# A change to a kernel

A Trainium2 kernel in raw Bass. Each change is traced through the code before it is run; then its result is given, and at the end why.

## The inputs

From the reference program:

~~~python
D_MODEL = 1024
BATCH = 1
SEQ = 256
DEPTH = 2
DEC_BATCH = 8
DEC_SEQ = 1
PAST_LEN = 2048
PAGE_SIZE = 128
HD_A = 64
H_A = D_MODEL // HD_A
D_A = H_A * HD_A
W_LORA = 64
A_LORA = 64
G_LORA = 128
A_COLS = 3 * D_A + W_LORA + A_LORA + G_LORA
RWKV_GN_EPS = 6.4e-4
HD_B = 128
H_B = D_MODEL // HD_B
D_B = H_B * HD_B
CONV_W = 4
GDN_CHUNK = 64
B_COLS = 4 * D_B + 2 * H_B
IN_COLS = A_COLS + B_COLS + 2 * D_MODEL
D_FF = 2816
N_SUB = 3
FFN_RES = 0.5
RMS_EPS = 1e-6
kernel_name = 'hybrid_rwkv7_gdn_macaron_decoder_step'
_drawn_inputs = setup_inputs
def setup_inputs(seed: int = 0) -> dict:
    key = jax.random.key(seed)
    ks = jax.random.split(key, 40)
    f32 = jnp.float32
    def nrm(k, shape, s):
        return jax.random.normal(k, shape, f32) * s
    def uni(k, shape, lo, hi):
        return jax.random.uniform(k, shape, f32, minval=lo, maxval=hi)
    return {
        'x_prompt': nrm(ks[0], (BATCH, SEQ, D_MODEL), 1.0),
        'x_sample': nrm(ks[1], (DEC_BATCH, DEC_SEQ, D_MODEL), 1.0),
        'c_prompt': nrm(ks[2], (BATCH, D_MODEL), 1.0),
        'c_sample': nrm(ks[3], (DEC_BATCH, D_MODEL), 1.0),
        'state_rwkv_shift': nrm(ks[4], (DEPTH, DEC_BATCH, A_COLS), 1.0),
        'state_rwkv_wkv': nrm(ks[5], (DEPTH, DEC_BATCH, H_A, HD_A, HD_A), 0.1),
        'state_gdn_conv': nrm(ks[6], (DEPTH, DEC_BATCH, CONV_W - 1, 3 * D_B), 0.5),
        'state_gdn_ssm': nrm(ks[7], (DEPTH, DEC_BATCH, H_B, HD_B, HD_B), 0.05),
        'w_ada': nrm(ks[8], (DEPTH, D_MODEL, 3 * N_SUB * D_MODEL), 0.5 * D_MODEL ** -0.5),
        'b_ada': nrm(ks[9], (DEPTH, 3 * N_SUB * D_MODEL), 0.02),
        'norm_pre': 1.0 + nrm(ks[10], (DEPTH, N_SUB, D_MODEL), 0.1),
        'norm_post': 1.0 + nrm(ks[11], (DEPTH, N_SUB, D_MODEL), 0.1),
        'ffn_up': nrm(ks[12], (DEPTH, 2, D_MODEL, 2 * D_FF), D_MODEL ** -0.5),
        'ffn_down': nrm(ks[13], (DEPTH, 2, D_FF, D_MODEL), D_FF ** -0.5),
        'w_in': nrm(ks[14], (DEPTH, D_MODEL, IN_COLS), D_MODEL ** -0.5),
        'w_out': nrm(ks[15], (DEPTH, D_MODEL, D_MODEL), D_MODEL ** -0.5),
        'rwkv_mu': uni(ks[16], (DEPTH, A_COLS), 0.0, 1.0),
        'rwkv_w0': uni(ks[17], (DEPTH, D_A), -6.0, -1.0),
        'rwkv_w2': nrm(ks[18], (DEPTH, W_LORA, D_A), 0.5 * W_LORA ** -0.5),
        'rwkv_a0': nrm(ks[19], (DEPTH, D_A), 0.1),
        'rwkv_a2': nrm(ks[20], (DEPTH, A_LORA, D_A), A_LORA ** -0.5),
        'rwkv_g2': nrm(ks[21], (DEPTH, G_LORA, D_A), G_LORA ** -0.5),
        'rwkv_k_k': 0.85 + nrm(ks[22], (DEPTH, D_A), 0.05),
        'rwkv_k_a': 1.0 + nrm(ks[23], (DEPTH, D_A), 0.05),
        'rwkv_r_k': nrm(ks[24], (DEPTH, H_A, HD_A), 0.1),
        'rwkv_ln_w': 1.0 + nrm(ks[25], (DEPTH, D_A), 0.1),
        'rwkv_ln_b': nrm(ks[26], (DEPTH, D_A), 0.02),
        'gdn_conv': nrm(ks[27], (DEPTH, CONV_W, 3 * D_B), CONV_W ** -0.5),
        'gdn_a_log': jnp.log(uni(ks[28], (DEPTH, H_B), 1.0, 16.0)),
        'gdn_dt_bias': jnp.log(jnp.expm1(uni(ks[29], (DEPTH, H_B), 0.001, 0.1))),
        'gdn_norm_w': 1.0 + nrm(ks[30], (DEPTH, HD_B), 0.1),
    }
def setup_inputs(seed=0):
    import zlib
    import numpy as np
    out = dict(_drawn_inputs(seed))
    spreads = {}
    factors = {'rwkv_ln_b': 8.0}
    for name, (base, spread) in spreads.items():
        noise = np.random.default_rng([zlib.crc32(name.encode()), seed]).standard_normal(out[name].shape)
        drawn = base * np.exp(spread * noise) if base else spread * noise
        out[name] = __import__('jax').numpy.asarray(drawn.astype(out[name].dtype))
    for name, factor in factors.items():
        out[name] = (out[name] * factor).astype(out[name].dtype)
    return out
~~~

## The kernel

This version passes the check below. Parts that the changes do not touch are left out, as marked.

~~~python
import itertools
from contextlib import ExitStack
import concourse.bass as bass
from concourse import mybir
F32, F32R = mybir.dt.float32, mybir.dt.float32r
ALU = mybir.AluOpType
ACT = mybir.ActivationFunctionType
AX_X = mybir.AxisListType.X
P = 128
DEPTH, D = 2, 1024
NT = D // P
NPR, NS = 256, 8
T = NPR + NS
C = 64
NC = NPR // C
NROW = NS + 1
H_A, HD_A = 16, 64
H_B, HD_B = 8, 128
# ... lines 19 to 21 left out
Q_TILES = Q_COLS // P
# ... lines 23 to 41 left out
UNITS = 16
HALVES = (slice(0, 64), slice(64, 128))
LN_EXP, SILU_TANH, SIGMOID = "natural_log_exp_and_others", "silu_and_others", "sigmoid_and_others"
TURNS = 76
PREP0, CONV0, SEQ0, MOUT, LAST_AT = 5, 28, 42, 54, 55
# ... lines 47 to 50 left out
class Signal:
    def __init__(self, sem, step=1):
        self.sem, self.step = sem, step
# ... lines 54 to 58 left out
    def one(self):
        self.posted += 1
        return self.step
    def all(self):
        return self.nth(self.posted)
    def next(self, eng, n=1):
        self.taken[id(eng)] = self.taken.get(id(eng), 0) + n
        return self.at(self.taken[id(eng)])
    def at(self, n):
        return self.nth(self.base + n)
    def nth(self, n):
        assert n > 0
        return self.step * n
def ffn_pieces(l, i_ffn, turn):
    if l or turn >= (FT + 6, ADA_LATE * (ADA_UNITS + 1))[i_ffn]:
        return 0
    return 2 if i_ffn == 0 and turn in (1, 3) else 1
def ffn_units(l, i_ffn, turn):
    first = sum(ffn_pieces(l, i_ffn, t) for t in range(turn))
    return sum(n % (ADA_UNITS + 1) < ADA_UNITS for n in range(first, first + ffn_pieces(l, i_ffn, turn)))
# ... lines 79 to 81 left out
TILES = [("in", 24), ("in", 25)]
TILES += [("in", b + j) for j in range(NT) for b in (NT, 0, 2 * NT)]
TILES += [("in", A_TILES + b + n) for n in range(H_B) for b in (0, NT, 2 * NT)]
# ... lines 85 to 92 stand in the diff
    for l in range(DEPTH):
        units = ada_units(0, ADA_FIRST, ADA_FFN) if l == 0 else []
        for t in range(FT):
# ... lines 96 to 104 left out
        if l + 1 < DEPTH:
            units += ada_units(l + 1, 0, ADA_FFN)
        first, piece = len(plan), 0
        for t in range(TURNS):
            plan += [(l, *k) for k in TILES[t:t + 1] if t > 1] or [(l, *k) for k in TILES[0:2] if t == 0]
# ... lines 110 to 123 left out
def ring_slots(plan, in_mixing):
    ended, count = [-1] * RING, [0] * RING
    slot, before, nth_load = [], [], []
# ... lines 127 to 139 left out
def build(nc, I, O):
    ctx = ExitStack()
    with ctx:
# ... lines 143 to 150 left out
        def signal(name, step=1):
            s = Signal(ctx.enter_context(nc.semaphore(name)), step)
            signals.append(s)
            return s
# ... lines 155 to 159 left out
        masks = sb("masks", 2, 64)
        level = sb("level", 2, 32)
# ... lines 162 to 166 left out
        xT = sb("xT", NT, T)
# ... lines 168 to 174 left out
        QK, HI_AT, ZG, WORK = A_TILES * T, A_TILES * T + Q_TILES * (T + 3), 15384, 21720
# ... lines 176 to 190 left out
        qk = part(big, QK, Q_TILES, T + 3)
# ... lines 192 to 213 left out
        last = part(big, ZG + 4160, 6, P)
        unit_rs_t = part(big, ZG + 5696, 2, T)
        g_lt = part(big, WORK, UNITS, C)
        g_at = part(big, WORK + 1024, UNITS, C)
        g_kbe = part(big, WORK + 2048, 2, H_B, HD_B)
# ... lines 219 to 243 left out
        g_states = (part(big, 20 * T, H_B, HD_B), part(big, 12 * T, H_B, HD_B))
# ... lines 245 to 257 left out
        rs = sb("rs", T)
        pcol = sb("pcol", 3 * P)
        ncol = sb("ncol", NT + A_TILES)
        modv = sb("modv", ADA_TILES, NROW)
        mod_a = sb("mod_a", 3 * NT, NROW)
# ... lines 263 to 272 left out
        ends = svx[:, 0:498]
# ... lines 274 to 293 left out
        banks = [ctx.enter_context(nc.psum_tensor(f"bank{n}", [P, 512], F32)) for n in range(8)]
# ... lines 295 to 301 left out
        lin_done = signal("lin_done")
        hi_ready = signal("hi_ready")
# ... lines 304 to 310 stand in the diff
        edge_tr = signal("edge_tr")
        c_ready = signal("c_ready")
# ... lines 313 to 315 left out
        pool_done = signal("pool_done")
        ada_evicted = signal("ada_evicted")
        ada_sum = signal("ada_sum")
        ada_taken = signal("ada_taken")
        sq_ready = signal("sq_ready")
        ss_done = signal("ss_done")
        rs_ready = signal("rs_ready")
        scaled = signal("scaled")
# ... lines 324 to 332 left out
        st_out = signal("st_out", 16)
# ... lines 334 to 361 left out
        gw_pe = signal("gw_pe")
# ... lines 363 to 397 left out
        lora_in, g2_in = signal("lora_in", 16), signal("g2_in", 16)
# ... lines 399 to 409 left out
        ends_taken = signal("ends_taken")
# ... lines 411 to 436 left out
        act_chain = signal("act_chain")
        dve_chain = signal("dve_chain")
# ... lines 439 to 441 left out
        def bm(ap, n):
            return ap.unsqueeze(1).to_broadcast([ap.shape[0], n, ap.shape[1]])
# ... lines 444 to 462 left out
        def gather(act, run):
# ... lines 464 to 470 left out
            for rows, cols, part_of in blocks():
                act.dma_start(lt_blocks[part_of, :, :].rearrange("u s t -> s u t"), lt[rows, :, cols]).then_inc(block_in.sem, block_in.one())
# ... lines 473 to 551 left out
        def invert_dve(dve, run, s):
# ... lines 553 to 555 left out
            if s % 2 == 0:
                by = level[:, n - 4, :].rearrange("p (a t) -> p a t", t=1 << n).unsqueeze(1).to_broadcast([P, UNITS, 32 >> n, 1 << n])
                dve.tensor_tensor(level_cols(x_b, n, 0), level_bank(2, n), by, ALU.mult).then_inc(inv_x.sem, inv_x.one())
# ... lines 559 to 566 left out
            dve.scalar_tensor_tensor(into, level_bank(3, 4), upper[:, n - 4:n - 3], tt_1, ALU.mult, ALU.add).then_inc(inv_t.sem, inv_t.one())
# ... lines 568 to 574 left out
        slot, before, nth_load = ring_slots(plan, in_mixing)
        where = {key: n for n, key in enumerate(plan)}
# ... lines 577 to 584 left out
        def loaded(eng, n):
            eng.wait_ge(w_in_slot[slot[n]].sem, w_in_slot[slot[n]].nth(nth_load[n]))
# ... lines 587 to 593 left out
        def low(dve, m):
            n, (kt, cols) = where[splits[m]], tile_size(*splits[m][1:])
            size = kt * cols
            dve.wait_ge(hi_ready.sem, hi_ready.nth(m + 1))
# ... lines 598 to 603 left out
        with nc.Block() as block:
            @block.sync
            def _(sp):
                sp.dma_start(c_rows[0:8, :], I["c_prompt"].rearrange("b (j f) -> (b j) f", f=P)).then_inc(c_in.sem, c_in.one())
                sp.dma_start(c_rows[8:72, :], I["c_sample"].rearrange("b (j f) -> (b j) f", f=P)).then_inc(c_in.sem, c_in.one())
                sp.dma_start(x_rows[:, :, :], I["x_prompt"][0].rearrange("(a p) f -> p a f", p=P)).then_inc(x_in.sem, x_in.one())
                sp.dma_start(xs_rows[0:64, :], I["x_sample"].rearrange("b a (j f) -> (b a j) f", f=P)).then_inc(x_in.sem, x_in.one())
            @block.gpsimd
            def _(pool):
# ... lines 613 to 618 left out
                pool.affine_select(out=ident[:, :], in_=ident[:, :], pattern=[[-1, P]], base=0, channel_multiplier=1,
                                   compare_op=ALU.not_equal, fill=1.0).then_inc(pool_done.sem, pool_done.one())
# ... lines 621 to 625 left out
                pool.memset(mean_all[:, :], 1.0 / D).then_inc(pool_done.sem, pool_done.one())
# ... lines 627 to 649 left out
                pool.memset(level[64:128, 0, 0:1], -1.0).then_inc(pool_done.sem, pool_done.one())
            @block.tensor
            def _(pe):
                pe.wait_ge(pool_done.sem, pool_done.nth(1))
# ... lines 654 to 664 left out
            def _(dve):
                dve.wait_ge(pool_done.sem, pool_done.nth(1))
                dve.tensor_tensor(ident64[:, :], ident[:, 0:64], ident[:, 64:128], ALU.add)
                dve.memset(q_decay[:, :], 0.0)
                dve.memset(ysel[:, :], 0.0).then_inc(dve_chain.sem, dve_chain.one())
                dve.wait_ge(dve_chain.sem, dve_chain.all())
                for g in range(4):
# ... lines 672 to 675 left out
                    dve.tensor_copy(ysel[q, NS * g:NS * g + NS], ident[q, 32 * g:32 * g + NS]).then_inc(dve_chain.sem, dve_chain.one())
                    dve.wait_ge(dve_chain.sem, dve_chain.all())
# ... lines 678 to 681 left out
            def _(sp):
                def k_tiles(w, m, c0, n):
                    return w[m, :, c0:c0 + n].rearrange("(k p) n -> p k n", p=P)
                def load(n):
# ... lines 686 to 688 left out
                    if before[n] >= 0:
                        sp.wait_ge(lin_done.sem, lin_done.nth(before[n] + 1))
# ... lines 691 to 695 left out
                    elif kind in ("up0", "up1"):
                        src = k_tiles(I["ffn_up"][:, int(kind[2])], m, (t % 2) * D_FF + t // 2 * P, P)
                    elif kind in ("down0", "down1"):
                        k0, o = DOWN[t % 3][0], t // 3
                        src = I["ffn_down"][m, int(kind[4])][k0 * P:(k0 + kt) * P, o * P:(o + 1) * P].rearrange(
                            "(k p) n -> p k n", p=P)
                    elif kind == "out":
                        src = k_tiles(I["w_out"], m, P * t, P)
# ... lines 704 to 709 stand in the diff
                        sp.wait_ge(lin_done.sem, done((lora_layer, "down0", 3 * NT - 1)))
# ... lines 711 to 716 stand in the diff
                def _(pe):
                    def mm(out, lhsT, rhs, start=True, stop=True):
                        return pe.matmul(out, lhsT, rhs, start=start, stop=stop)
                    def weights(key):
                        m, n = split_no[key], where[key]
                        kt, cols = tile_size(*key[1:])
                        pe.wait_ge(lo_ready.sem, lo_ready.nth(m + 1))
# ... lines 724 to 743 left out
                    def ada_piece():
                        b, u = divmod(next(pe_piece), ADA_UNITS + 1)
                        if u == ADA_UNITS:
                            pe.wait_ge(ada_evicted.sem, ada_evicted.nth(b + 1))
# ... lines 748 to 752 left out
                        if u == 0 and b:
                            pe.wait_ge(ada_taken.sem, ada_taken.nth(b))
# ... lines 755 to 778 left out
                    def ffn(i_ffn):
                        for t in range(FT):
# ... lines 781 to 788 left out
                            if i_ffn == 1 and t % 2 and t // 2 < H_B:
                                n = t // 2
                                rows, e = slice(32 * (n % 4), 32 * (n % 4) + NS), n // 4
# ... lines 792 to 811 left out
                        if l == 0:
                            pe.wait_ge(ada_taken.sem, ada_taken.nth((ADA_FFN, ADA_MIX + ADA_FFN)[i_ffn]))
                        mean_square()
                    out_base = (0, NT + PROJ + NT)
                    if l == 0:
                        pe.wait_ge(sel_ready.sem, sel_ready.next(pe))
                        pe.wait_ge(pool_done.sem, pool_done.nth(2))
# ... lines 819 to 840 left out
                    def loras(s):
                        if s == 0:
                            pe.wait_ge(lora_x.sem, lora_x.next(pe))
                            pe.wait_ge(lora_in.sem, lora_in.nth(2 * (l + 1)))
# ... lines 845 to 940 left out
                    def samples(s):
# ... lines 942 to 966 left out
                        if s == 10:
                            pe.wait_ge(ys_ready.sem, ys_ready.next(pe))
                            if l == 0:
                                pe.wait_ge(ada_taken.sem, ada_taken.nth(ADA_MIX + ADA_FFN - ADA_LATE))
                            else:
                                pe.wait_ge(ada_taken.sem, ada_taken.nth(len(ada)))
# ... lines 973 to 978 left out
                        if s == 12:
                            pe.wait_ge(s_act.sem, s_act.at(3))
                            mm(banks[7][:, 64:128], ones_half[:, :], rs[:, 0:64]).then_inc(s_pe.sem, s_pe.one())
# ... lines 982 to 987 left out
                    def row_scalars():
                        pe.wait_ge(rows_ready.sem, rows_ready.next(pe))
                        pe.wait_ge(ends_taken.sem, ends_taken.at(1))
# ... lines 991 to 1000 left out
                    def group_norm(j, s):
# ... lines 1002 to 1008 left out
                            mm(out[:, 0:NPR], centre[:, :], pa[:, j, 0:NPR]).then_inc(gn_mean.sem, gn_mean.one())
                        if s == 1:
# ... lines 1011 to 1017 stand in the diff
                            mm(banks[4][:, NPR:2 * NPR], lora_g2[j], pa[:, 25, 0:NPR]).then_inc(gn_gate.sem, gn_gate.one())
                    def head(n, s):
# ... lines 1020 to 1027 left out
                        if s == 1:
# ... lines 1029 to 1033 left out
                            for c in range(NC):
                                hf, cp = HALVES[c % 2], c // 2
# ... lines 1036 to 1040 left out
                            else:
                                pe.wait_ge(ends_taken.sem, ends_taken.at(1))
# ... lines 1043 to 1047 left out
                    for t in range(TURNS):
# ... lines 1049 to 1060 left out
                        if t == LAST_AT:
# ... lines 1062 to 1072 left out
                        if t - SAMP0 < 7:
                            samples(t - SAMP0)
                        ada_pieces(mix_pieces(l, t))
# ... lines 1076 to 1086 stand in the diff
                                pe.wait_ge(sg_taken.sem, sg_taken.at(1))
                            if 2 * cp + g == 2:
                                pe.wait_ge(qk_taken.sem, qk_taken.at(1))
                            for n in range(4 * g, 4 * g + 4):
                                for hf in HALVES:
                                    i = mm(banks[(4, 5, 6, 0)[2 * cp + g]][hf, (n % 4) * P:(n % 4 + 1) * P],
                                           g_lt[hf, 2 * n + cp, :], g_bv(hf, cp, n))
                            i.then_inc(gw_pe.sem, gw_pe.one())
                    def attend(c):
                        hf, cp = HALVES[c % 2], c // 2
                        for n in range(H_B):
                            vn = g_vn[hf, n, :] if c else g_bv(hf, 0, n)
                            i = mm(banks[5 + n // 4][:, (n % 4) * P:(n % 4 + 1) * P], g_kd(hf, cp, n), vn)
# ... lines 1100 to 1111 stand in the diff
                        for n in range(H_B):
                            g, e = n % 4, n // 4
                            rows = slice(32 * g, 32 * g + NS)
                            mm(banks[3][rows, e * P:(e + 1) * P], qk[:, 16 + n, 259:267], ident[:, :])
                            i = mm(banks[3][rows, 256 + e * P:256 + (e + 1) * P], qk[:, 8 + n, 259:267], ident[:, :])
# ... lines 1117 to 1124 left out
                    def post_sum(c):
# ... lines 1126 to 1128 left out
                        elif c < NC:
# ... lines 1130 to 1136 left out
                    for c in range(1, NC):
# ... lines 1138 to 1142 left out
                        hf, cp = HALVES[c % 2], c // 2
# ... lines 1144 to 1169 left out
                def _(act):
                    def row_load(dst, src):
                        act.dma_start(dst, src).then_inc(rows_in.sem, rows_in.one())
                    def tiles(ap):
                        return ap.rearrange("(j f) -> j f", f=P)
                    def load_parameters(m):
# ... lines 1176 to 1192 left out
                        act.dma_start(O["sample_gdn_conv"][m, :, 0:2, :], I["state_gdn_conv"][m, :, 1:3, :]).then_inc(st_out.sem, st_out.one())
                    def ada_piece():
# ... lines 1195 to 1199 left out
                        elif u == ADA_UNITS:
                            act.wait_ge(ada_sum.sem, ada_sum.nth(b + 1))
                            act.copy(modv[:, 4 * ada[b][1]:4 * ada[b][1] + 4, :],
                                     banks[7][:, 256:256 + 4 * NROW].rearrange("p (m r) -> p m r", m=4)).then_inc(ada_taken.sem, ada_taken.one())
# ... lines 1204 to 1211 left out
                    def square_input(start=False):
                        for j in range(NT):
                            if j == 0 or not start:
                                act.wait_ge(x_ready.sem, x_ready.next(act))
                            act.activation(h[:, j, :], xT[:, j, :], ACT.Square).then_inc(sq_ready.sem, sq_ready.one())
# ... lines 1217 to 1223 stand in the diff
                            if j:
                                act.wait_ge(act_chain.sem, before_it)
                                act.copy(hi[:, j - 1, :], h[:, j - 1, :]).then_inc(cut_ready.sem, cut_ready.one())
                            before_it = affine
                    def normalise(bank=7):
                        act.wait_ge(ss_done.sem, ss_done.next(act))
                        rsqrt(rs[:, :], banks[bank][:, 0:T], 1.0, 0).then_inc(rs_ready.sem, rs_ready.one())
                        act.wait_ge(rs_ready.sem, rs_ready.all())
                    def leave(o, bank, key, sub, square, scale=1.0):
                        act.wait_ge(lin_done.sem, done((l, *key)))
                        act.activation(square, bank[:, 0:T], ACT.Square, scale=scale).then_inc(sq_ready.sem, sq_ready.one())
                        act.activation(y[:, o, 0:NPR], bank[:, 0:NPR], ACT.Copy, scale=mod_g[:, NT * sub + o, 0:1])
                        act.copy(y[:, o, NPR:T], bank[:, NPR:T]).then_inc(out_taken.sem, out_taken.one())
                    def ffn(i_ffn):
                        enter(2 * i_ffn, hi_ffn)
                        act.preload_act_table_set(SILU_TANH)
                        for t in range(FT):
# ... lines 1241 to 1251 left out
                            if i_ffn == 1 and l + 1 < DEPTH and t == 2:
# ... lines 1253 to 1265 left out
                    if l == 0:
                        act.preload_act_table_set(SILU_TANH)
                        load_parameters(0)
                        act.wait_ge(pool_done.sem, pool_done.nth(2))
# ... lines 1270 to 1275 stand in the diff
                            act.copy(xT[:, j:j + 4, a * P:(a + 1) * P], banks[n][:, :].rearrange("p (j t) -> p j t", j=4))
                        act.copy(xT[:, :, NPR:T], banks[5][:, 0:64].rearrange("p (b j) -> p j b", j=NT)).then_inc(x_ready.sem, x_ready.one())
                        square_input(True)
# ... lines 1279 to 1287 stand in the diff
                    for m in range(0 if l else 2):
                        high(act, m)
# ... lines 1290 to 1294 left out
                    def dense(t):
                        k, (kind, i) = t, TILES[t]
# ... lines 1297 to 1303 left out
                        elif k < A_TILES + Q_TILES:
                            if k == A_TILES:
                                act.wait_ge(pads.sem, pads.next(act))
                            act.copy(qk[:, i - A_TILES, 3:T + 3], src)
                            o = act.copy(ends_q[:, :, i - A_TILES], bank[:, NPR - 3:T])
                        elif kind == "ab":
                            o = act.copy(abr[0:8, i, :], bank[0:8, 0:T])
                        elif i < NT:
                            o = act.copy(zs[:, i, :], src)
                        else:
                            if i == NT:
# ... lines 1315 to 1320 stand in the diff
                        for j in (2 * s, 2 * s + 1):
                            for g, bias in enumerate((w0, a0)):
                                act.wait_ge(lora_done.sem, lora_done.at(2 * j + g + 1))
                                act.activation(qk[:, NT * g + j, 3:T + 3], banks[2 + 2 * (j % 2) + g][:, 0:T], ACT.Sigmoid,
# ... lines 1325 to 1350 left out
                    def conv_tap(m):
# ... lines 1352 to 1357 left out
                        act.activation(conv_acc[m], qk[:, i, 0:NPR], ACT.Copy, scale=convw[:, 0, i:i + 1]).then_inc(conv_tapped.sem, conv_tapped.one())
                    def conv_silu(m):
                        i = NT * (m % 3) + m // 3
                        act.wait_ge(conv_ready.sem, conv_ready.at(m + 1))
                        act.activation(qk[:, i, 3:NPR + 3], conv_acc[m], ACT.Silu).then_inc(conv_done.sem, conv_done.one())
# ... lines 1363 to 1372 left out
                    def last_state():
# ... lines 1374 to 1376 left out
                        for g in range(2):
                            act.dma_start(O["prompt_rwkv_wkv"][l, 0].rearrange("(j g) v k -> g v j k", g=2)[g],
                                          ws_a[64 * g:64 * g + 64, :, :]).then_inc(st_out.sem, st_out.one())
                        act.dma_start(pa[:, 2 * NT:3 * NT, 0:P], I["rwkv_g2"][l].rearrange("p (j f) -> p j f", f=P)).then_inc(g2_in.sem, g2_in.one())
                    def ends_out():
                        act.wait_ge(ends_tr.sem, ends_tr.next(act))
                        act.wait_ge(mo_taken.sem, mo_taken.at(1))
# ... lines 1384 to 1401 stand in the diff
                            act.wait_ge(samp_silu.sem, samp_silu.next(act))
                        else:
                            act.wait_ge(unit_ss.sem, unit_ss.at(n))
                        act.activation(unit_t, qk[:, n:n + NT + 1:NT, 3:T + 3], ACT.Square).then_inc(unit_sq.sem, unit_sq.one())
# ... lines 1406 to 1414 left out
                    def rows(s):
# ... lines 1416 to 1463 left out
                    def samples(s):
# ... lines 1465 to 1478 left out
                        if s == 11:
                            act.wait_ge(s_pe.sem, s_pe.at(4))
                            act.activation(rs[:, 0:64], banks[7][:, 0:64], ACT.Square).then_inc(s_act.sem, s_act.one())
                        if s == 12:
                            act.wait_ge(s_pe.sem, s_pe.at(5))
                            rsqrt(rs[:, 64:128], banks[7][:, 64:128], 1.0 / HD_A, 2).then_inc(s_act.sem, s_act.one())
# ... lines 1485 to 1493 left out
                    for t in range(TURNS):
# ... lines 1495 to 1530 left out
                        if t == CONV0 + Q_TILES:
                            act.wait_ge(samp_conv.sem, samp_conv.next(act))
                            act.activation(qk[:, :, NPR + 3:T + 3], convs, ACT.Silu).then_inc(samp_silu.sem, samp_silu.one())
# ... lines 1534 to 1558 left out
                    act.wait_ge(lin_done.sem, done((l, *TILES[PROJ - 1])))
# ... lines 1560 to 1566 left out
                    act.wait_ge(inv_t.sem, inv_t.at(6))
                    see_state(0)
                    see_state(1)
# ... lines 1570 to 1576 stand in the diff
                        if c and c < NC:
                            act.wait_ge(post_ss.sem, post_ss.at(c))
                        act.activation(post_t[c][1], src, ACT.Square).then_inc(post_sq.sem, post_sq.one())
                        return act.copy(y[:, :, post_cols[c]], src)
                    def post_scale(c):
                        act.wait_ge(post_ss.sem, post_ss.at(c + 1))
                        if c and c < NC:
                            act.wait_ge(scaled.sem, scaled.at(2 * NT + c))
                        bank = banks[3 if c < NC else 1][:, 0:512 if c < NC else 64]
                        rsqrt(post_t[c][0], bank.rearrange("p (n t) -> p n t", n=H_B), 1.0 / HD_B, 0).then_inc(post_rs.sem, post_rs.one())
                    def post_cut(c):
                        act.wait_ge(scaled.sem, scaled.next(act))
# ... lines 1589 to 1610 left out
                    act.dma_start(O["prompt_gdn_ssm"][l, 0].rearrange("h k v -> k h v"), g_states[(NC - 1) % 2][:, :, :]).then_inc(st_out.sem, st_out.one())
                    act.wait_ge(merged.sem, merged.at(NC + 1))
                    load_samples(samp_both, sa_in)
                    def state_piece(t):
                        n, even = t // 2 - 1, t % 2 == 0
                        if t and even and n < H_B:
                            act.wait_ge(s2_done.sem, s2_done.at(n + 1))
                            act.dma_start(sample_state(O["sample_gdn_ssm"][l], n), gs_kept[n % 3]).then_inc(gk_out[n % 3].sem, gk_out[n % 3].one())
# ... lines 1619 to 1637 left out
                    act.wait_ge(st_out.sem, st_out.all())
                @block.vector
                def _(dve):
                    def tt(out, a, b, op=ALU.mult):
                        return dve.tensor_tensor(out, a, b, op)
                    def stt(out, a, s, b, op0, op1):
                        return dve.scalar_tensor_tensor(out, a, s, b, op0, op1)
                    def take_parameters():
# ... lines 1646 to 1653 left out
                        dve.tensor_scalar(ncol[:, 0:NT], k_a, -1.0, 1.0, ALU.mult, ALU.add)
                        dve.tensor_scalar(ncol[:, NT:NT + A_TILES], mu, -1.0, 1.0, ALU.mult, ALU.add)
                        tt(shp[:, :, :], shp[:, :, :], bc(mu, NS)).then_inc(dve_chain.sem, dve_chain.one())
                        dve.wait_ge(dve_chain.sem, dve_chain.all())
                    def conditioning(first, last):
                        dve.wait_ge(ada_taken.sem, ada_taken.nth(ada.index((l, last - 1)) + 1))
                        m = slice(4 * first, 4 * last)
                        tt(modv[:, m, :], modv[:, m, :], bc(bada[:, m], NROW), ALU.add).then_inc(dve_chain.sem, dve_chain.one())
                        dve.wait_ge(dve_chain.sem, dve_chain.all())
                    def scales(s):
                        sub, m = slice(NT * s, NT * (s + 1)), 3 * NT * s
                        stt(mod_a[:, sub, :], modv[:, m + NT:m + 2 * NT, :], 1.0, bc(npre[:, sub], NROW), ALU.add, ALU.mult).then_inc(dve_chain.sem, dve_chain.one())
                        dve.wait_ge(dve_chain.sem, dve_chain.all())
                    def gate_of(s):
                        sub, m = slice(NT * s, NT * (s + 1)), 3 * NT * s
# ... lines 1669 to 1684 stand in the diff
                                tt(h_lo[:, n, :], h[:, n, :], hi[:, n, :].bitcast(F32), ALU.subtract).then_inc(h_ready.sem, h_ready.one())
                    def sub_out(s):
                        dve.wait_ge(out_taken.sem, out_taken.at((NT, NT + PROJ + NT, NT + PROJ + 2 * NT)[s]))
                        ys = y[:, :, NPR:T]
                        tt(ys, ys, mod_g[:, NT * s:NT * (s + 1), 1:NROW]).then_inc(dve_chain.sem, dve_chain.one())
                        dve.wait_ge(dve_chain.sem, dve_chain.all())
                        dve.wait_ge(rs_ready.sem, rs_ready.next(dve))
                        for j in range(NT + 1):
                            if j < NT:
                                tt(y[:, j, :], y[:, j, :], rs[:, :]).then_inc(dve_chain.sem, dve_chain.one())
                                normed = dve_chain.all()
                            if j:
                                dve.wait_ge(dve_chain.sem, before_it)
                                tt(xT[:, j - 1, :], xT[:, j - 1, :], y[:, j - 1, :], ALU.add).then_inc(x_ready.sem, x_ready.one())
                            before_it = normed
                    def next_layer():
                        dve.wait_ge(ada_taken.sem, ada_taken.nth(ada.index((l + 1, ADA_FFN - 1)) + 1))
                        m = slice(0, 4 * ADA_FFN)
                        tt(modv[:, m, :], modv[:, m, :], bc(bada[:, m], NROW), ALU.add).then_inc(dve_chain.sem, dve_chain.one())
                        dve.wait_ge(dve_chain.sem, dve_chain.all())
# ... lines 1705 to 1707 left out
                    def ffn(i_ffn):
                        sub_in(2 * i_ffn, hi_ffn)
                        for t in range(FT):
# ... lines 1711 to 1718 left out
                            tt(hid, hid, banks[2 + t % 2][:, 0:T]).then_inc(dve_chain.sem, dve_chain.one())
                            dve.wait_ge(dve_chain.sem, dve_chain.all())
                            dve.tensor_copy(hid_hi[:, t, :], hid).then_inc(dve_chain.sem, dve_chain.one())
                            dve.wait_ge(dve_chain.sem, dve_chain.all())
# ... lines 1723 to 1731 left out
                        if i_ffn == 1 and l + 1 < DEPTH:
                            take_parameters()
# ... lines 1734 to 1739 stand in the diff
                    for m in range(0 if l else 2):
                        low(dve, m)
                    ffn(0)
# ... lines 1743 to 1749 stand in the diff
                        for n in range(2):
                            i = dve.tensor_scalar(upper[:, n:n + 1], upper[:, n:n + 1], 0.5 ** (4 + n), 1.0, ALU.mult, ALU.add)
                        i.then_inc(dve_chain.sem, dve_chain.one())
                        dve.wait_ge(dve_chain.sem, dve_chain.all())
                    def settle(i):
                        i.then_inc(dve_chain.sem, dve_chain.one())
                        dve.wait_ge(dve_chain.sem, dve_chain.all())
                    def dense(t):
                        k, (kind, i) = t, TILES[t]
                        ahead(dve, low, (l, kind, i))
                        if k < A_TILES:
                            dve.wait_ge(out_taken.sem, out_taken.at(NT + k + 1))
                            stt(pa[:, i, 1:NPR], banks[k % 2][:, 0:NPR - 1], mu[:, i:i + 1], pa[:, i, 1:NPR], ALU.mult,
# ... lines 1763 to 1767 left out
                    def prep(j, s):
                        r, k, v = (pa[:, NT * n + j, 0:NPR] for n in range(3))
                        if s == 0:
# ... lines 1771 to 1774 left out
                            dve.tensor_tensor_scan(gc_i, carry[:, 0:NPR], sw[j], 0.0, ALU.mult, ALU.add).then_inc(scanned.sem, scanned.one())
# ... lines 1776 to 1839 left out
                    def rows(s):
# ... lines 1841 to 1852 left out
                        if s == 1:
                            dve.wait_ge(gdn_rows_a.sem, gdn_rows_a.next(dve))
                            dve.wait_ge(ends_taken.sem, ends_taken.at(1))
                            dve.memset(banks[5][:, 64:72], 0.0)
                            dve.tensor_copy(q_decay[0:8, NS:2 * NS], row[6][:, NPR:T])
                            stt(row[7], row[6], -1.0, row[1], ALU.mult, ALU.mult).then_inc(rows_ready.sem, rows_ready.one())
# ... lines 1859 to 1870 left out
                    def head(n, s):
                        if s == 0:
# ... lines 1873 to 1877 left out
                            for c in range(NC):
                                hf, cp = HALVES[c % 2], c // 2
# ... lines 1880 to 2034 left out
                    for c in range(NC):
                        hf, cp = HALVES[c % 2], c // 2
# ... lines 2037 to 2166 left out
~~~

## The check

Each version is built for the chip and then run in the instruction-level simulator with its race detector on. The run must end, and the outputs must be finite and agree with the reference within bounds. A version can fail by a data race, a semaphore race, a deadlock, NaN or inf, wrong values, a read of memory that it has not written, or a refusal by the build. The simulator fills memory that was never written with NaN and refuses most reads of bytes that still belong to an earlier tile.

## Change 1, to the kernel above

~~~diff
--- before.py
+++ after.py
@@ -85,8 +85,8 @@
 TILES += [("ab", 0), ("ab", 1)] + [("zg", n) for n in range(3 * NT)]
 def mix_pieces(l, turn):
     if l == 0:
-        return 1 if turn < 75 else 0
-    return 1 if turn % 2 == 0 or turn in (1, 3) else 0
+        return 1 if turn != 1 else 0
+    return 1 if turn % 2 == 0 or turn in (3, 5) else 0
 def weight_plan():
     plan = ada_units(0, 0, ADA_FIRST)
     in_mixing = set()
@@ -304,7 +304,7 @@
         lo_ready = signal("lo_ready")
         lora_done = signal("lora_done")
         rows_in = signal("rows_in", 16)
-        masks_in = signal("masks_in", 16)
+        side_out = signal("side_out", 16)
         tr_done = signal("tr_done")
         cols_ready = signal("cols_ready")
         x_ready = signal("x_ready")
@@ -704,6 +704,18 @@
                     else:
                         src = k_tiles(I["w_in"], m, {"in": 0, "ab": AB_COL, "zg": Z_COL}[kind] + cols * t, cols)
                     sp.dma_start(ring[:, slot[n], 0:kt * cols].rearrange("p (k n) -> p k n", k=kt), src).then_inc(into.sem, into.one())
+                def ends(m):
+                    sp.wait_ge(ends_taken.sem, ends_taken.nth(m + 1))
+                    for dst, rows, n in ((O["prompt_rwkv_shift"][m].rearrange("b (j f) -> (b j) f", f=P), 26, 0),
+                                         (O["sample_rwkv_shift"][m, 0:4].rearrange("b (j f) -> (b j) f", f=P), 104, 1),
+                                         (O["sample_rwkv_shift"][m, 4:8].rearrange("b (j f) -> (b j) f", f=P), 104, 2),
+                                         (O["prompt_gdn_conv"][m, 0].rearrange("i (j f) -> (i j) f", f=P), 72, 3)):
+                        sp.dma_start(dst, last[0:rows, n, :]).then_inc(side_out.sem, side_out.one())
+                    for n in range(2):
+                        for b in range(4):
+                            sp.dma_start(O["sample_gdn_conv"][m, 4 * n + b, 2].rearrange("(j f) -> j f", f=P),
+                                         last[24 * b:24 * b + 24, 4 + n, :]).then_inc(side_out.sem, side_out.one())
+                ends_layer = 0
                 lora_layer = 0
                 for n in sorted(range(len(plan)), key=lambda n: before[n]):
                     if lora_layer < DEPTH and before[n] >= where[(lora_layer, "down0", 3 * NT - 1)]:
@@ -711,6 +723,9 @@
                         for name, rows in (("w2", HALVES[0]), ("a2", HALVES[1])):
                             sp.dma_start(lora_w2a2[rows, :], I["rwkv_" + name][lora_layer]).then_inc(lora_in.sem, lora_in.one())
                         lora_layer += 1
+                    if ends_layer < DEPTH and before[n] >= where[(ends_layer, *TILES[LAST_AT + 2])]:
+                        ends(ends_layer)
+                        ends_layer += 1
                     load(n)
             for l in range(DEPTH):
                 @block.tensor
@@ -1011,7 +1026,7 @@
                             pe.wait_ge(gn_sq.sem, gn_sq.at(j + 1))
                             mm(out[:, NPR:2 * NPR], ones_half[:, :], gn_square).then_inc(gn_sum.sem, gn_sum.one())
                             if j == 0:
-                                pe.wait_ge(g2_in.sem, g2_in.next(pe))
+                                pe.wait_ge(g2_in.sem, g2_in.nth(3 + l))
                             else:
                                 pe.wait_ge(gn_out.sem, gn_out.at(j))
                             pe.wait_ge(gdn_dve.sem, gdn_dve.at(min(H_B, GN0 + j - HEAD0)))
@@ -1076,11 +1091,13 @@
                     pe.wait_ge(inv_t.sem, inv_t.at(6))
                     pe.wait_ge(inv_c.sem, inv_c.at(3))
                     pe.wait_ge(out_taken.sem, out_taken.at(NT + PROJ))
-                    for c in range(1, NC):
-                        hf, cp = HALVES[c % 2], c // 2
+                    for chunks in ((1, 2), (3,)):
                         for n in range(H_B):
-                            i = mm(banks[c][:, n * C:(n + 1) * C], g_kbe[hf, cp, n, :], g_lt[hf, 2 * n + cp, :])
-                        i.then_inc(gw_pe.sem, gw_pe.one())
+                            for c in chunks:
+                                hf, cp = HALVES[c % 2], c // 2
+                                i = mm(banks[c][:, n * C:(n + 1) * C], g_kbe[hf, cp, n, :], g_lt[hf, 2 * n + cp, :])
+                                if n == H_B - 1:
+                                    i.then_inc(gw_pe.sem, gw_pe.one())
                     for cp in range(2):
                         for g in range(2):
                             if 2 * cp + g == 1:
@@ -1100,12 +1117,12 @@
                         i.then_inc(gc_sp.sem, gc_sp.one())
                         if c:
                             pe.wait_ge(gc_yc.sem, gc_yc.at(c))
+                        y_c = [banks[4][:, n * C:(n + 1) * C] for n in range(H_B)]
+                        for n in range(H_B if c else 0):
+                            mm(y_c[n], g_states[(c - 1) % 2][:, n, :], qk[:, n, 3 + c * C:3 + (c + 1) * C], n == 0, False)
                         for n in range(H_B):
                             vn = g_vn[hf, n, :] if c else g_bv(hf, 0, n)
-                            out = banks[4][:, n * C:(n + 1) * C]
-                            if c:
-                                mm(out, g_states[(c - 1) % 2][:, n, :], qk[:, n, 3 + c * C:3 + (c + 1) * C], True, False)
-                            i = mm(out, vn, g_at[hf, 2 * n + cp, :], c == 0, True)
+                            i = mm(y_c[n], vn, g_at[hf, 2 * n + cp, :], c == 0, c == 0 or n == H_B - 1)
                         i.then_inc(gc_y.sem, gc_y.one())
                     def sample_rows():
                         pe.wait_ge(zeroed.sem, zeroed.next(pe))
@@ -1217,7 +1234,10 @@
                     def enter(sub, hi):
                         for j in range(NT + 1):
                             if j < NT:
-                                act.wait_ge(scaled.sem, scaled.next(act))
+                                if l or sub:
+                                    act.wait_ge(scaled.sem, scaled.next(act))
+                                elif j == 0:
+                                    act.wait_ge(scaled.sem, scaled.next(act, NT))
                                 act.activation(h[:, j, 0:NPR], h[:, j, 0:NPR], ACT.Identity, bias=modv[:, 3 * NT * sub + j, 0:1],
                                                scale=mod_a[:, NT * sub + j, 0:1]).then_inc(act_chain.sem, act_chain.one())
                                 affine = act_chain.all()
@@ -1270,6 +1290,9 @@
                         act.wait_ge(edge_tr.sem, edge_tr.nth(1))
                         act.activation(c32[:, :, 0:NROW], banks[6][:, 0:72].rearrange("p (r j) -> p j r", j=NT), ACT.Silu).then_inc(c_ready.sem, c_ready.one())
                         act.preload_act_table_set(LN_EXP)
+                        act.wait_ge(pool_done.sem, pool_done.nth(3))
+                        act.dma_start(masks[64:128, :, :], masks[0:64, :, :]).then_inc(g2_in.sem, g2_in.one())
+                        act.dma_start(level[64:128, :, :], level[0:64, :, :]).then_inc(g2_in.sem, g2_in.one())
                         act.wait_ge(edge_tr.sem, edge_tr.nth(2))
                         for n in range(4):
                             a, j = n // 2, 4 * (n % 2)
@@ -1279,9 +1302,6 @@
                         ada_pieces(ADA_UNITS)
                         normalise(0)
                         ada_pieces(ADA_FIRST * (ADA_UNITS + 1) - ADA_UNITS)
-                        act.wait_ge(pool_done.sem, pool_done.nth(3))
-                        act.dma_start(masks[64:128, :, :], masks[0:64, :, :]).then_inc(masks_in.sem, masks_in.one())
-                        act.dma_start(level[64:128, :, :], level[0:64, :, :]).then_inc(masks_in.sem, masks_in.one())
                     else:
                         square_input()
                         normalise()
@@ -1315,6 +1335,7 @@
                                 act.wait_ge(y_done.sem, y_done.at(NC))
                             if i == NT + 7:
                                 act.wait_ge(st_out.sem, st_out.all())
+                                act.wait_ge(side_out.sem, side_out.nth(12 * (l + 1)))
                             o = act.copy(gates[:, i - NT, :], src)
                         o.then_inc(out_taken.sem, out_taken.one())
                     def loras(s):
@@ -1384,18 +1405,6 @@
                         for n, (_, count) in enumerate(LAST):
                             i = act.copy(last[0:count, n, :], banks[5 + n // 4][0:count, (n % 4) * P:(n % 4 + 1) * P])
                         i.then_inc(ends_taken.sem, ends_taken.one())
-                        act.wait_ge(ends_taken.sem, ends_taken.all())
-                        LO = ((O["prompt_rwkv_shift"][l].rearrange("b (j f) -> (b j) f", f=P), 26, 0),
-                              (O["sample_rwkv_shift"][l, 0:4].rearrange("b (j f) -> (b j) f", f=P), 104, 1),
-                              (O["sample_rwkv_shift"][l, 4:8].rearrange("b (j f) -> (b j) f", f=P), 104, 2),
-                              (O["prompt_gdn_conv"][l, 0].rearrange("i (j f) -> (i j) f", f=P), 72, 3))
-                        for dst, rows, n in LO:
-                            act.dma_start(dst, last[0:rows, n, :]).then_inc(st_out.sem, st_out.one())
-                        for n in range(2):
-                            for b in range(4):
-                                act.dma_start(
-                                    O["sample_gdn_conv"][l, 4 * n + b, 2].rearrange("(j f) -> j f", f=P),
-                                    last[24 * b:24 * b + 24, 4 + n, :]).then_inc(st_out.sem, st_out.one())
                     def unit_square(n):
                         if n == 0:
                             act.wait_ge(conv_done.sem, conv_done.at(Q_TILES))
@@ -1570,7 +1579,7 @@
                     act.wait_ge(s_pe.sem, s_pe.at(3))
                     see_state(2)
                     for c in range(1, NC):
-                        act.wait_ge(gw_pe.sem, gw_pe.at(c))
+                        act.wait_ge(gw_pe.sem, gw_pe.at(max(2, c)))
                         act.copy(wt[:, c, :, :].rearrange("p n t -> p (n t)"), banks[c][:, :]).then_inc(gw_act.sem, gw_act.one())
                     def post_square(c, bank):
                         src = bank.rearrange("p (n t) -> p n t", n=H_B)
@@ -1669,16 +1678,26 @@
                         stt(mod_g[:, sub, :], modv[:, m + 2 * NT:m + 3 * NT, :], FFN_RES,
                             bc(npost[:, sub], NROW), ALU.mult, ALU.mult).then_inc(dve_chain.sem, dve_chain.one())
                         dve.wait_ge(dve_chain.sem, dve_chain.all())
+                    def scaled_x(j):
+                        tt(h[:, j, 0:NPR], xT[:, j, 0:NPR], rs[:, 0:NPR]).then_inc(scaled.sem, scaled.one())
+                    def first_scales():
+                        dve.wait_ge(rs_ready.sem, rs_ready.next(dve))
+                        tt(h[:, :, NPR:T], xT[:, :, NPR:T], bm(rs[:, NPR:T], NT)).then_inc(dve_chain.sem, dve_chain.one())
+                        for j in range(1, NT):
+                            scaled_x(j)
                     def sub_in(s, hi):
-                        dve.wait_ge(rs_ready.sem, rs_ready.next(dve))
+                        begun = l == 0 and s == 0
                         hs, shift = h[:, :, NPR:T], modv[:, 3 * NT * s:3 * NT * s + NT, 1:NROW]
-                        for a, b, op in ((xT[:, :, NPR:T], bm(rs[:, NPR:T], NT), ALU.mult), (hs, mod_a[:, NT * s:NT * (s + 1), 1:NROW], ALU.mult),
-                                         (hs, shift, ALU.add)):
-                            tt(hs, a, b, op).then_inc(dve_chain.sem, dve_chain.one())
+                        if not begun:
+                            dve.wait_ge(rs_ready.sem, rs_ready.next(dve))
+                            tt(hs, xT[:, :, NPR:T], bm(rs[:, NPR:T], NT)).then_inc(dve_chain.sem, dve_chain.one())
+                        dve.wait_ge(dve_chain.sem, dve_chain.all())
+                        for b, op in ((mod_a[:, NT * s:NT * (s + 1), 1:NROW], ALU.mult), (shift, ALU.add)):
+                            tt(hs, hs, b, op).then_inc(dve_chain.sem, dve_chain.one())
                             dve.wait_ge(dve_chain.sem, dve_chain.all())
                         for j in range(NT + BEHIND):
-                            if j < NT:
-                                tt(h[:, j, 0:NPR], xT[:, j, 0:NPR], rs[:, 0:NPR]).then_inc(scaled.sem, scaled.one())
+                            if j < (1 if begun else NT):
+                                scaled_x(j)
                             if j >= BEHIND:
                                 n = j - BEHIND
                                 dve.wait_ge(cut_ready.sem, cut_ready.next(dve))
@@ -1734,6 +1753,7 @@
                             next_layer()
                         sub_out(2 * i_ffn)
                     if l == 0:
+                        first_scales()
                         take_parameters()
                         conditioning(0, ADA_FIRST)
                         scales(0)
@@ -1743,7 +1763,7 @@
                     sub_in(1, hi_in)
                     if l == 0:
                         dve.wait_ge(pool_done.sem, pool_done.nth(3))
-                        dve.wait_ge(masks_in.sem, masks_in.next(dve, 2))
+                        dve.wait_ge(g2_in.sem, g2_in.nth(2))
                         stt(centre[:, :], ones_half[:, :], -1.0 / HD_A, ident[:, :], ALU.mult, ALU.add)
                         dve.tensor_reduce(upper[:, :], level[:, :, :], AX_X, ALU.add).then_inc(dve_chain.sem, dve_chain.one())
                         dve.wait_ge(dve_chain.sem, dve_chain.all())
~~~

### Trace

1. Hunks in order.
- `mix_pieces`: layer 0 skips turn 1 instead of turn 75. Layer 1 moves its odd extras from (1, 3) to (3, 5).
- Signal `masks_in` goes and `side_out` (step 16) comes.
- SP gets `ends(m)`, placed among the ring loads at tile `TILES[LAST_AT + 2]`.
- PE `group_norm` waits `g2_in.nth(3 + l)`.
- PE interleaves chunks 1 and 2 into banks 1 and 2.
- PE `attend` does all state products into bank 4 first, then all `vn` products.
- ACT `enter` waits once for 8 in layer 0 sub 0.
- The mask DMAs move earlier and count on `g2_in`.
- ACT `dense` adds a `side_out` wait, and the DMAs leave `ends_out`.
- ACT waits `gw_pe.at(max(2, c))`.
- DVE gets `scaled_x`, `first_scales` and a changed `sub_in`, and its mask wait is renamed.

2. `mix_pieces`. Layer 0 before: turns 0..74 give 75. After: 76 turns less turn 1 give 75. Layer 1 before: 38 even turns plus 2 give 40. After: also 40. From turn 5 on, layer 1 has the same running count, and its last piece stays at turn 74. In layer 0, the running count after turn t is t instead of t+1, and piece 75 falls in turn 75. Can a wait then come before its piece? `ada_taken.nth(ADA_MIX + ADA_FFN - ADA_LATE)` stands in `samples(10)`, and `SAMP0` and the calls for s of 7 and above are left out. The printed guard runs `samples` before `ada_pieces` only for s under 7, so s = 10 is not on that early path. Bank 7 columns 64:128 are written at s = 12, behind that wait. The exact turn cannot be read, so a small doubt remains. The visible PE call takes its piece count from this same function.

3. `g2_in` values. The two mask DMAs post 16 each, reaching 32; layer 0's g2 load reaches 48 and layer 1's 64. DVE waits `nth(2)` = 32. PE waits `nth(3)` = 48 and `nth(4)` = 64. Can the layer 0 g2 load help DVE past 32 while a mask DMA is pending? That load is issued in `last_state`, after it puts out `prompt_rwkv_wkv`, which is mixing work. DVE makes its wait before any mixing preparation, so both mask DMAs have finished before that load. At PE's 48 all three must be in. The Trainium skill's DMA page warns that two transfers sharing a semaphore may fill each other's count; here each wait asks for the full total of everything in flight. Not a semaphore race.

4. Mask DMAs, earlier place. They still follow `pool_done.nth(3)`, the printed final Pool increment being the `level` memset, with 1 on `ident` and 2 on `mean_all` (lines between are left out). Pool shows no wait on ACT. Destination rows 64:128 are read by DVE behind `g2_in.nth(2)`. Moving the wait ahead of `edge_tr.nth(2)` only delays ACT.

5. `ends(m)`. Index 57 of `TILES`: 2 + 24 + 24 = 50, two "ab" at 50 and 51, so 57 is ("zg", 5). It exists in both layers, and the following tiles, output and FFN loads supply a later `before[n]`. `ends_taken` is posted once per layer in `ends_out`, which agrees with the `.at(1)` waits, so `nth(m + 1)` is 1 then 2. Transfers: 4 + 2*4 = 12 per layer, so `side_out.nth(12 * (l + 1))` is 192 then 384. Layer 1's 12 are issued only behind `ends_taken` 2, after ACT has passed layer 0's wait, so no early completion fills the first count.

6. Could SP and ACT block each other? SP stops at `ends` before any load that needs tile 57 consumed. Loads with a smaller `before` are already issued, and a tile's own `before` is an earlier plan entry, so every tile through turn 57 is loaded. `ends_out` needs the transposes of turn 55. Its ACT turn is left out, but the ring allows further tiles beyond 57 before a held load matters. ACT's `side_out` wait is at `i == NT + 7`, i = 15, turn 67; by then `ends_taken` was posted earlier in ACT's own order. No cycle appears.

7. Bytes of `last`. It spans ZG+4160 to ZG+4928. If `zs` and `gates` lie consecutively from ZG (the declaration is left out), gates 7 covers 3960..4224 and is the first overlap, matching `i == NT + 7`. The new wait stands before that copy. The removed `act.wait_ge(ends_taken.sem, ends_taken.all())` guarded only the DMAs that left with it; SP has the same wait.

8. Chunk interleave. c = 1 uses rows 64:128, cp 0, bank 1; c = 2 uses rows 0:64, cp 1, bank 2. Different row tiles may run together but into different banks, which the PSUM rule permits. At n = 7, gw_pe reaches 1, then 2; chunk 3 gives 3. ACT waits 2, 2, 3, so it reads bank 1 and bank 2 only after both are finished, and bank 3 at 3. The total is unchanged, so the later `gw_pe` counts hold.

9. `attend` flags, c = 1. First loop: n = 0 has start True, clearing the written bits of bank 4 on all quadrants; n = 1..7 have start False onto clear bits and overwrite disjoint 64-column pieces. Second loop: start False everywhere, so each adds to its own piece. Does clearing lose a partial sum? Only n = 0 clears, before anything is written. The skill's PSUM page names exactly this idiom for groups with disjoint columns. c = 0: start True each, one product per piece, nothing accumulated. c = 3 is as c = 1. `stop` changes no data by the same page. The `gc_yc` wait still precedes the first write, and the `vn` operand is already read by the preceding products into banks 5 and 6.

10. `first_scales`. `rs_ready` follows `ss_done`, so PE has read all squares in `h` before DVE overwrites it. It posts scaled 7 times (j = 1..7); `sub_in` with `begun` posts j = 0, the eighth. ACT's `next(act, NT)` asks for 8. Are `modv` and `mod_a` ready then? j = 0 is issued after `conditioning`, `scales` and their chain waits, so 8 implies them. Later counts continue from 8, agreeing with `2 * NT + c`.

11. Sample columns: the first `tt` posts `dve_chain`; `sub_in` waits `dve_chain.all()` before the multiply, then again before the shift. When not begun, the same wait follows the `tt` directly. `rs_ready.next(dve)` is called once either way.

12. DVE now waits `rs_ready` before `take_parameters`. Does `normalise(0)` depend on `take_parameters`? The printed ACT path to it needs `edge_tr`, the squares and `ADA_UNITS` ada pieces; the printed ada eviction is ACT's. Part of PE's opening is left out, so this edge stays unseen, and no printed line makes a cycle.

13. Forecast: no fault follows from the printed lines. The riskiest new access is the gates copy over `last`, with the DMAs on another queue; `side_out.nth(12 * (l + 1))` closes it. Residual doubt lies in the hidden turn of `samples(10)` and PE's opening, both of which would be a deadlock.

Verdict before the run: it passes the check (chance of passing: 84 in 100).

### Result

The version passed the check. It also gave the right result on a Trainium2 chip.

## Why change 1 passed

A near version failed with a data race:

~~~text
RaceCondition: Single-core race (core 0)
READ(modv) without proper synchronization with prior op WRITE(modv) which is DVE instruction #42, but this READ is only synchronized with DVE instructions through #25.
Prior Instruction I-12168 : DVE TensorTensor wait:S[ada_taken]>=4 out=[dt.float32@modv_set:[[648, 128], [1, 144]]] in=[dt.float32@modv_set:[[648, 128], [1, 144]], dt.float32@pcol_set:[[384, 128], [1, 16], [0, 9]]] op=AluOpType.add  update:S[dve_chain]++1
[cut]
~~~

From that version to this one:

~~~diff
--- before.py
+++ after.py
@@ -1120,8 +1120,8 @@
                         y_c = [banks[4][:, n * C:(n + 1) * C] for n in range(H_B)]
                         for n in range(H_B if c else 0):
-                            mm(y_c[n], g_states[(c - 1) % 2][:, n, :], qk[:, n, 3 + c * C:3 + (c + 1) * C], True, False)
+                            mm(y_c[n], g_states[(c - 1) % 2][:, n, :], qk[:, n, 3 + c * C:3 + (c + 1) * C], n == 0, False)
                         for n in range(H_B):
                             vn = g_vn[hf, n, :] if c else g_bv(hf, 0, n)
-                            i = mm(y_c[n], vn, g_at[hf, 2 * n + cp, :], c == 0, True)
+                            i = mm(y_c[n], vn, g_at[hf, 2 * n + cp, :], c == 0, c == 0 or n == H_B - 1)
                         i.then_inc(gc_y.sem, gc_y.one())
                     def sample_rows():
@@ -1235,5 +1235,8 @@
                         for j in range(NT + 1):
                             if j < NT:
-                                act.wait_ge(scaled.sem, scaled.next(act))
+                                if l or sub:
+                                    act.wait_ge(scaled.sem, scaled.next(act))
+                                elif j == 0:
+                                    act.wait_ge(scaled.sem, scaled.next(act, NT))
                                 act.activation(h[:, j, 0:NPR], h[:, j, 0:NPR], ACT.Identity, bias=modv[:, 3 * NT * sub + j, 0:1],
                                                scale=mod_a[:, NT * sub + j, 0:1]).then_inc(act_chain.sem, act_chain.one())
@@ -1681,5 +1684,5 @@
                         dve.wait_ge(rs_ready.sem, rs_ready.next(dve))
                         tt(h[:, :, NPR:T], xT[:, :, NPR:T], bm(rs[:, NPR:T], NT)).then_inc(dve_chain.sem, dve_chain.one())
-                        for j in range(NT):
+                        for j in range(1, NT):
                             scaled_x(j)
                     def sub_in(s, hi):
@@ -1694,5 +1697,5 @@
                             dve.wait_ge(dve_chain.sem, dve_chain.all())
                         for j in range(NT + BEHIND):
-                            if j < NT and not begun:
+                            if j < (1 if begun else NT):
                                 scaled_x(j)
                             if j >= BEHIND:
~~~

The easiest place to break is the early scaling in layer 0. `first_scales` now runs before `conditioning` and `scales`, yet ACT's `enter` reads `bias=modv[...]` and `scale=mod_a[...]`, guarded only by `scaled`. That semaphore must therefore also show that the parameters are finished.

In the near version `first_scales` used `range(NT)` and posted all 8 counts early. `enter` waited for one count per tile, and `sub_in` skipped `scaled_x` when `begun`. ACT could pass its waits before `conditioning` had added the bias.

The message names that write: a DVE TensorTensor add into modv behind `S[ada_taken]>=4`, 144 elements on each partition, which is 16 tiles of 9 rows. The read was ordered only through DVE #25, while the write is #42. The reading instruction is cut from the message; in the printed lines the only read of modv outside DVE is ACT's `activation` in `enter`.

Here `range(1, NT)` posts 7 early. `sub_in` issues `scaled_x(0)` after `dve.wait_ge(dve_chain.sem, dve_chain.all())`, which follows the adds in `conditioning` and the `mod_a` write. ACT's `scaled.next(act, NT)` needs 8, so it cannot pass without that last post. The rule comes from code and message: a count posted by compute instructions orders those instructions and the compute that their engine issued before its last needed increment, and nothing later.

The diff's `attend` lines mend a separate fault that the message does not report. In the near version every state product for c of 1 and above had start True, so each cleared bank 4's written bits, and the later `vn` products would have overwritten pieces 0 to 6 instead of adding.

The trace in hindsight. Step 10 decided it: seven early posts, with the eighth behind `conditioning` and `scales`. Step 9 was right on the flags that the near version also had wrong.

Step 2 has one false count: "the running count after turn t is t". At turn 0 it is 1; t holds from turn 1 on. The total of 75 stands.

Step 13 puts the riskiest access at "the gates copy over `last`"; the near run broke at the `modv` read instead, which step 10 had closed.

The pass settles, for the simulated run, the doubts in steps 2 and 12 about the hidden turn of `samples(10)` and PE's opening: neither deadlocked. Steps 2, 4, 6, 7 and 12 rested partly on left-out lines; step 7 assumed where `zs` and `gates` lie.

To carry over. When work is hoisted ahead of a parameter update, check whether the semaphore it posts also told another engine that the parameters were ready, and that the last increment needed by the wait ahead of the first read of them is still issued after the update.
